# A change to a kernel

A Trainium2 kernel in raw Bass. Each change is traced through the code before it is run; then its result is given, and at the end why.

## The inputs

From the reference program:

~~~python
D_MODEL = 1024
BATCH = 1
SEQ = 512
DEPTH = 1
DEC_BATCH = 1
DEC_SEQ = 64
PAST_LEN = 256
CHUNK = 64
D_CONV = D_MODEL
CONV_A_WIDTH = 3
N_HEADS = 8
HEAD_K = 128
HEAD_V = 128
KEY_DIM = N_HEADS * HEAD_K
VAL_DIM = N_HEADS * HEAD_V
QKV_DIM = 2 * KEY_DIM + VAL_DIM
CONV_B_WIDTH = 4
D_FF = 4 * D_MODEL
N_ADA = 6
EPS = 1e-6
IN_SPLITS = (D_CONV, D_CONV, D_CONV, KEY_DIM, KEY_DIM, VAL_DIM, VAL_DIM, N_HEADS, N_HEADS, D_MODEL, D_MODEL)
D_IN = sum(IN_SPLITS)
kernel_name = 'hybrid_shortconv_gdn_stream_step'
_drawn_inputs = setup_inputs
def setup_inputs(seed: int = 0) -> dict:
    key = jax.random.key(seed)
    ks = jax.random.split(key, 32)
    nrm = lambda k, shape, s: jax.random.normal(k, shape, jnp.float32) * s
    L = DEPTH
    dt = jnp.exp(jax.random.uniform(ks[20], (L, N_HEADS), jnp.float32, np.log(1e-3), np.log(1e-1)))
    return {
        'x_prompt': nrm(ks[0], (BATCH, SEQ, D_MODEL), 1.0),
        'x_sample': nrm(ks[1], (DEC_BATCH, DEC_SEQ, D_MODEL), 1.0),
        'cache_conv_a': nrm(ks[2], (L, DEC_BATCH, CONV_A_WIDTH - 1, D_CONV), 1.0),
        'cache_conv_qkv': nrm(ks[3], (L, DEC_BATCH, CONV_B_WIDTH - 1, QKV_DIM), 1.0),
        'state_delta': nrm(ks[4], (L, DEC_BATCH, N_HEADS, HEAD_K, HEAD_V), 0.1),
        'c_prompt': nrm(ks[5], (BATCH, D_MODEL), 1.0),
        'c_sample': nrm(ks[6], (DEC_BATCH, D_MODEL), 1.0),
        'ada_w': nrm(ks[7], (L, D_MODEL, N_ADA * D_MODEL), D_MODEL ** -0.5),
        'ada_b': nrm(ks[8], (L, N_ADA * D_MODEL), 0.02),
        'norm1_g': 1.0 + nrm(ks[9], (L, D_MODEL), 0.02),
        'norm2_g': 1.0 + nrm(ks[10], (L, D_MODEL), 0.02),
        'w_in': nrm(ks[11], (L, D_MODEL, D_IN), D_MODEL ** -0.5),
        'conv_a_w': nrm(ks[12], (L, CONV_A_WIDTH, D_CONV), CONV_A_WIDTH ** -0.5),
        'conv_qkv_w': nrm(ks[13], (L, CONV_B_WIDTH, QKV_DIM), CONV_B_WIDTH ** -0.5),
        'a_log': jnp.log(jax.random.uniform(ks[14], (L, N_HEADS), jnp.float32, 1.0, 16.0)),
        'dt_bias': dt + jnp.log(-jnp.expm1(-dt)),
        'out_norm_g': 1.0 + nrm(ks[15], (L, HEAD_V), 0.02),
        'w_a_out': nrm(ks[16], (L, D_CONV, D_MODEL), D_CONV ** -0.5),
        'w_b_out': nrm(ks[17], (L, VAL_DIM, D_MODEL), VAL_DIM ** -0.5),
        'w_o': nrm(ks[18], (L, D_MODEL, D_MODEL), D_MODEL ** -0.5),
        'w_ff1': nrm(ks[19], (L, D_MODEL, D_FF), D_MODEL ** -0.5),
        'w_ff2': nrm(ks[21], (L, D_FF, D_MODEL), D_FF ** -0.5),
        'final_ada_w': nrm(ks[22], (D_MODEL, 2 * D_MODEL), D_MODEL ** -0.5),
        'final_ada_b': nrm(ks[23], (2 * D_MODEL,), 0.02),
        'final_norm_g': 1.0 + nrm(ks[24], (D_MODEL,), 0.02),
    }
def setup_inputs(seed=0):
    import zlib
    import numpy as np
    out = dict(_drawn_inputs(seed))
    spreads = {}
    factors = {'norm2_g': 4.569,
     'out_norm_g': 22.59,
     'final_norm_g': 28.458,
     'final_ada_b': 3.03,
     'cache_conv_a': 5.16}
    for name, (base, spread) in spreads.items():
        noise = np.random.default_rng([zlib.crc32(name.encode()), seed]).standard_normal(out[name].shape)
        drawn = base * np.exp(spread * noise) if base else spread * noise
        out[name] = __import__('jax').numpy.asarray(drawn.astype(out[name].dtype))
    for name, factor in factors.items():
        out[name] = (out[name] * factor).astype(out[name].dtype)
    return out
~~~

## The kernel

This version passes the check below. Parts that the changes do not touch are left out, as marked.

~~~python
import concourse.bass as bass
from concourse import mybir
from concourse.bass import ds
F32 = mybir.dt.float32
F32R = mybir.dt.float32r
ALU = mybir.AluOpType
ACT = mybir.ActivationFunctionType
P = 128
D = 1024
KT = D // P
TP, TS = 512, 64
T = TP + TS
HALF = T // 2
CH = 64
NCH = T // CH
H = 8
HP = H // 2
WA, WB = 3, 4
LEVELS = 6
NEXP = 5
EPS = 1e-6
NQKV = 24
DFF = 4096
C_PB, C_PC, C_PH, C_QKV, C_Z, C_AB, C_GA, C_GB = 0, 1024, 2048, 3072, 6144, 7168, 7184, 8208
N_QKV, N_MIX, N_TAIL, N_WA, N_WB, N_WO, N_FF = 0, 24, 56, 72, 80, 88, 96
# ... lines 26 to 39 left out
    def link(self, ins):
        ins.then_inc(self.sem, 1)
        self.n += 1
        self.wait()
    def wait(self):
        self.eng.wait_ge(self.sem, self.base + self.n)
    def note(self, ins):
        ins.then_inc(self.sem, 1)
        self.n += 1
    def loop(self, i, per):
        self.base, self.start, self.per = self.base + self.n + i * per, self.base + self.n, per
        self.n = 0
    def end(self, passes):
        assert self.n == self.per, (self.n, self.per)
        self.base, self.n = self.start + passes * self.per, 0
def whole(eng, value):
    return value if isinstance(value, int) else eng.compute_val(value)
def build(nc, t_in, t_out):
    SB0 = -(-nc.sbuf_base // 32) * 32
    cur = [SB0]
    def sb(name, shape, dt=F32, at=None):
        size = 4
        for s in shape[1:]:
            size *= s
        size = -(-size // 32) * 32
        if at is None:
            at = cur[0]
            cur[0] += size
        return nc.alloc_sbuf_tensor_at(name, shape, dt, offset=at)
    def region(size):
        at = cur[0]
# ... lines 71 to 74 left out
    xT = sb("xT", [P, KT, T], at=r_x)
    a_hi = sb("a_hi", [P, KT, T], F32R)
    a_lo = sb("a_lo", [P, KT, T], F32R)
# ... lines 78 to 81 left out
    qkv = sb("qkv", [P, NQKV, T], at=r_q)
    Q, K, V = qkv[:, 0:8, :], qkv[:, 8:16, :], qkv[:, 16:24, :]
# ... lines 84 to 92 left out
    ident = sb("ident", [P, P])
    ones = sb("ones", [P, P])
    id64 = sb("id64", [P, CH])
    neg = sb("neg", [P, CH])
    lvl = sb("lvl", [P, LEVELS, CH])
    vecs = sb("vecs", [P, NVEC])
    mod = sb("mod", [P, 4, 16, 2])
    scales = sb("scales", [P, 3, KT, 2])
    rows = sb("rows", [P, T])
# ... lines 102 to 108 stand in the diff
    xp = sb("xp", [P, 2, 584], at=r_xp)
    r_acc = region(2 * 584 * 4)
    acc = sb("acc", [P, 2, 584], at=r_acc)
    r_ds = cur[0]
# ... lines 113 to 116 left out
    vrows = sb("vrows", [P, 3, P], at=r_ds + 26624)
    mrow = sb("mrow", [P, 512], at=r_ds + 28160)
# ... lines 119 to 138 stand in the diff
    AS = 3
    ada_w = sb("ada_w", [P, AS, 2 * D], at=r_ds)
    rs = sb("rs", [P, 2, T], at=r_ds + 24576)
    og = [sb("og_0", [P, T], at=r_rows), sb("og_1", [P, T], at=r_ds + 29184)]
# ... lines 143 to 153 stand in the diff
        ab_split ab_hi_done ab_ready ab_rows tok_t tok_done spilled x_back_in
# ... lines 155 to 163 left out
    S = {n: nc.alloc_semaphore(n) for n in names}
# ... lines 165 to 167 left out
    A = t_in
    w_in, w_a, w_b, w_o = A["w_in"][0], A["w_a_out"][0], A["w_b_out"][0], A["w_o"][0]
    w_ff1, w_ff2 = A["w_ff1"][0], A["w_ff2"][0]
    def wt(w, col, row=0):
        return w.rearrange("(k p) n -> p k n", p=P)[:, ds(row, KT) if not isinstance(row, int) else slice(row, row + KT),
                                                    ds(col, P)]
# ... lines 174 to 180 left out
    def _(sp):
# ... lines 182 to 208 left out
        def load(n, group, j, src):
            if not (isinstance(group, int) and group == 0):
                value = whole(sp, n - 3)
                sp.wait_ge(S["zeros_ready"], 1)
                sp.wait_ge(S["w_lo_done"], value)
            sp.dma_start(w_raw[:, j, :, :], src).then_inc(raw_full[j], 16)
        for j in range(4):
            load(j, 0, j, wt(w_in, C_QKV + j * P))
        sp.wait_ge(S["xt_done"], KT)
        sp.dma_start(x_spill, xT[:, :, :]).then_inc(S["spilled"], 16)
# ... lines 219 to 228 stand in the diff
            with sp.Fori(0, 2) as i:
# ... lines 230 to 249 left out
    def _(pool):
        ch = Chain(pool, S["pool_own"])
# ... lines 252 to 259 left out
        ch.link(pool.affine_select(out=ident[:, :], in_=ident[:, :], compare_op=ALU.not_equal, fill=1.0, base=0,
                                   pattern=[[-1, P]], channel_multiplier=1))
# ... lines 262 to 300 left out
                pool.tensor_copy(xp[:, b, 515:518], cache_v[:, n, :]).then_inc(S["pads_done"], 1)
                pool.wait_ge(S["bank_free"], n + 1 + 2)
                pool.tensor_copy(tails_v[:, 0, n, :], xp[:, b, 512:515])
                pool.tensor_copy(tails_v[:, 1, n, :], xp[:, b, 579:582]).then_inc(S["tails_done"], 1)
# ... lines 305 to 307 left out
        def pads(i):
            value = whole(pool, i + 1)
            pool.wait_ge(S["vecs_done"], 1)
            pool.wait_ge(S["prod_free"], value)
            pool.memset(acc[:, 0, 0:2], 0.0)
            pool.tensor_copy(acc[:, 0, 514:516], cache_a[:, i, :]).then_inc(S["pads_a"], 1)
        def tails_of(i):
# ... lines 315 to 325 stand in the diff
            pool.wait_ge(S["at_done"], c + 1)
            for l in range(LEVELS):
                if l == 3:
                    pool.wait_ge(S["mt_done"], c + 1)
                elif l > 3:
                    pool.wait_ge(S["p1_ready"], c * NEXP + (l - 3))
                m = lvl[:, l, :].unsqueeze(1).to_broadcast([P, HP, CH])
# ... lines 333 to 344 stand in the diff
        chunk_blocks(KT)
        pool.wait_ge(S["s_done"], NCH + 1)
        pool.dma_start(t_out["s_s"][0, 0].rearrange("h k v -> k h v"), st[:, :, :]).then_inc(S["s_out"], 16)
        def ada_load(m):
# ... lines 349 to 351 left out
            src = ada_v[:, k, 2 * D * r:2 * D * (r + 1)] if r < 3 else fin_v[:, k, :]
# ... lines 353 to 372 left out
    def _(pe):
        T_ = nc.tensor
# ... lines 375 to 388 left out
                last.then_inc(S["tile_done"], 1)
# ... lines 390 to 443 left out
        pe.wait_ge(S["ab_rows"], 1)
        pe.wait_ge(S["row_a"], 3)
# ... lines 446 to 464 stand in the diff
                pe.wait_ge(S["sq_ready"], 2 * c + g + 1)
                last = T_.matmul(bank[:, :], ones[:, :], sq[:, g], start=True, stop=True)
            last.then_inc(S["ss_ready"], 1)
        def turn(c):
            pe.wait_ge(S["kq_done"], c + 1)
            pe.wait_ge(S["vc_done"], c + 1)
            for hp in range(HP):
                T_.transpose(B0[:, hp * P:(hp + 1) * P], kq[:, 0, 2 * hp:2 * hp + 2, :].rearrange("p h i -> p (h i)"), ident[:, :])
# ... lines 473 to 479 stand in the diff
        def first_inverse(c):
            value = whole(pe, c + 1)
            pe.wait_ge(S["pool_ready"], 1)
            pe.wait_ge(S["mt_done"], value)
# ... lines 484 to 486 left out
        def step_p(c, l):
            block_of = whole(pe, c * LEVELS + l + 1)
            sem, value = (S["m0_done"], c + 1) if l == 1 else (S["m_done"], c * NEXP + l - 1)
            value = whole(pe, value)
            pe.wait_ge(S["pool_ready"], 1)
            pe.wait_ge(S["nb_done"], block_of)
            pe.wait_ge(sem, value)
            for p, hp, h, b in heads:
                last = T_.matmul(B3[b, hp * CH:(hp + 1) * CH], nb[b, l % 3, hp, :], mm[b, 0, hp, :],
                                 start=True, stop=True)
            last.then_inc(S["p1_ready"], 1)
        def step_x(c, l):
            if l == 1:
                pe.wait_ge(S["at_done"], c + 1)
            value = whole(pe, c * NEXP + l)
            pe.wait_ge(S["pool_ready"], 1)
            pe.wait_ge(S["p1_done"], value)
            for p, hp, h, b in heads:
                if l < NEXP:
                    T_.matmul(B2[b, hp * CH:(hp + 1) * CH], mm[b, 1, hp, :], p1[b, hp, :], start=True, stop=True)
# ... lines 507 to 528 stand in the diff
            pe.wait_ge(S["qd_done"], c + 1)
            for p, hp, h, b in heads:
                bank = (B0, B1)[p]
# ... lines 532 to 534 left out
            for p, hp, h, b in heads:
                bank = (B2, B3)[p]
                last = T_.matmul(bank[:, hp * P:(hp + 1) * P], kdt[b, hp, :], vn[b, hp, :], start=True, stop=True)
            last.then_inc(S["ds_ready"], 1)
        def mixed(n0, c, own):
# ... lines 540 to 581 stand in the diff
        def ada_late(r, k):
# ... lines 583 to 651 left out
    def _(act):
        AC = nc.scalar.activation
        ch = Chain(act, S["act_own"])
        def w_split(n, group, j):
            act.wait_ge(raw_full[j], 16 * (group + 1))
            AC(w_hi[:, j % 2, :, :], w_raw[:, j, :, :], ACT.Copy).then_inc(S["w_hi_done"], 1)
        def bank(b):
# ... lines 659 to 662 left out
        for g, name in enumerate(("c_p", "c_s")):
            a0 = VEC[name][0]
            last = AC(c_act[:, :, g], vecs[:, a0:a0 + KT], ACT.Silu)
# ... lines 666 to 674 stand in the diff
            else:
                act.wait_ge(S["pool_ready"], 1)
            AC(acc[:, b, 0:T], xT[:, f, :], ACT.Square).then_inc(S["sq_done"], 1)
        def rstd(out, banks, name, n, scale):
# ... lines 679 to 684 left out
        def ada_rows(bk, dst, n, r):
            act.wait_ge(S["ada0_used"] if r == 0 else S["ada_used"], n)
            AC(dst[:, :], bk[:, :], ACT.Copy).then_inc(S["ada_row_sb"], 1)
# ... lines 688 to 726 stand in the diff
            act.wait_ge(S["tile_done"], n + 1)
            if also:
# ... lines 729 to 736 stand in the diff
            ch.wait()
# ... lines 738 to 752 stand in the diff
            q_v = Q.rearrange("p (hp e) t -> p e hp t", e=2)
# ... lines 754 to 758 left out
        with act.Fori(0, KT) as i:
            n0 = N_MIX + 4 * i
            ch.loop(i, 2)
            chunk_norms(i)
            evac(n0, 0, xp[:, 0, 0:T], also="u_done", value=i + 1)
            free(n0, 6 + i, 0)
            step_copy(i, 1)
            evac(n0 + 1, 1, xp[:, 1, 0:T])
            free(n0 + 1, 6 + i, 1)
            step_copy(i, 2)
            step_copy(i, 3)
            step_copy(i, 4)
            evac(n0 + 2, 0, xp[:, 0, 0:T], also="prod_done", value=i + 1)
            free(n0 + 2, 6 + i, 2)
            step_copy(i, 5)
            chunk_out(i)
            evac(n0 + 3, 1, xT[:, i, :])
            free(n0 + 3, 6 + i, 3)
            ch.end(KT)
        chunk_norms(KT)
        act.wait_ge(S["kq_done"], NCH)
        act.wait_ge(S["vc_done"], NCH)
        for j in range(4):
            n, t = N_TAIL + j, j // 2
            if j % 2 == 0:
                evac(n, 0, V[:, t, :], ACT.Copy)
            else:
                evac(n, 1, K[:, t, :], ACT.Copy)
            free(n, 14, j)
            for l in {0: (1,), 1: (2, 3, 4), 2: (5,), 3: ()}[j]:
                step_copy(KT, l)
            if j == 2:
                chunk_out(KT)
        for t in range(2):
            act.wait_ge(S["bank_free"], N_TAIL + 4 + 2)
            AC(V[:, t, :], V[:, t, :], ACT.Silu).then_inc(S["z_done"], 1)
# ... lines 795 to 810 left out
        act.wait_ge(S["tile_done"], N_WA)
# ... lines 812 to 852 left out
        for t in range(KT):
            n, b = N_WO + t, t % 2
            evac(n, b, xp[:, b, 0:T], also="tmp_free", value=16 + t + 1)
# ... lines 856 to 864 stand in the diff
                    n, b, t = n0 + 4 * i + j, j % 2, 4 * i + j
# ... lines 866 to 897 left out
    def _(dve):
        V_ = nc.vector
        TT, TS_, STT = V_.tensor_tensor, V_.tensor_scalar, V_.scalar_tensor_tensor
        ch = Chain(dve, S["dve_own"])
        GR = ((0, slice(0, TP)), (1, slice(TP, T)))
        def lo_split(n, j):
            dve.wait_ge(S["w_hi_done"], n + 1)
            TT(w_lo[:, j % 2, :, :], w_raw[:, j, :, :], w_hi[:, j % 2, :, :].bitcast(F32), ALU.subtract)\
                .then_inc(S["w_lo_done"], 1)
        dve.wait_ge(S["vecs_t"], 1)
# ... lines 908 to 913 stand in the diff
            src = bk.rearrange("p (s j q) -> p j s q", s=4, j=4)[:, :, :, 0:2]
# ... lines 915 to 923 left out
        dve.wait_ge(S["mod_done"], 1)
# ... lines 925 to 988 stand in the diff
        dve.wait_ge(S["tok_done"], 1)
        V_.memset(bias[:, 7:8], 0.0).then_inc(S["u_done"], 1)
        par = [(p, slice(64 * p, 64 * p + 64)) for p in range(2)]
# ... lines 992 to 1032 stand in the diff
            TT(mm[:, g:2], mm[:, g:2], B2[:, g * HP * CH:].rearrange("p (g h i) -> p g h i", h=HP, i=CH), ALU.add)\
                .then_inc(S["m_done"], 1)
            dve.wait_ge(S["m_done"], c * NEXP + l)
        def state(c):
            dve.wait_ge(S["ds_ready"], c + 1)
            for h in range(H):
                hp, bk = h // 2, (B2, B3)[h % 2]
                last = STT(st[:, h, :], st[:, h, :], eg[:, h, CH - 1:CH], bk[:, hp * P:(hp + 1) * P], ALU.mult, ALU.add)
            last.then_inc(S["s_done"], 1)
            dve.wait_ge(S["s_done"], c + 2)
        c0 = VEC["conv_a_w"][0]
        caw = vecs[:, c0:c0 + WA * KT].rearrange("p (j n) -> p j n", j=WA)
# ... lines 1045 to 1051 stand in the diff
            step_add(i, 1)
            dve.wait_ge(S["bank_free"], n0 + 1 + 3)
            dve.wait_ge(S["pads_a"], i + 1)
# ... lines 1055 to 1060 stand in the diff
            ch.link(TS_(acc[:, 1, 0:WM], acc[:, 0, 0:WM], caw[:, 0, ds(i, 1)], None, ALU.mult))
            ch.link(STT(acc[:, 1, 0:WM], acc[:, 0, 1:1 + WM], caw[:, 1, ds(i, 1)], acc[:, 1, 0:WM], ALU.mult, ALU.add))
            step_add(i, 3)
            STT(acc[:, 1, 0:WM], acc[:, 0, 2:2 + WM], caw[:, 2, ds(i, 1)], acc[:, 1, 0:WM], ALU.mult, ALU.add)\
                .then_inc(S["prod_free"], 1)
            step_add(i, 4)
            dve.wait_ge(S["bank_free"], n0 + 2 + 3)
            dve.wait_ge(S["prod_free"], i + 2)
            TT(U[:, i, 0:TP], acc[:, 1, 0:TP], xp[:, 0, 0:TP], ALU.mult)
            TT(U[:, i, TP:T], acc[:, 1, TP + 2:T + 2], xp[:, 0, TP:T], ALU.mult).then_inc(S["u_done"], 1)
            lo_split(n0 + 4, 0)
            step_add(i, 5)
            state(i)
            lo_split(n0 + 5, 1)
            ch.end(KT)
        chunk_decay(KT)
# ... lines 1077 to 1088 stand in the diff
        with dve.Fori(1, KT // 2 - 1) as i:
            for j in range(4):
# ... lines 1091 to 1149 left out
        for t in range(KT):
# ... lines 1151 to 1157 left out
            if t == 2:
                ch.link(columns(2, B3, "ada_b", 32))
                scale_of(1, 2, 0, "norm2_g").then_inc(S["mod_done"], 1)
                dve.wait_ge(S["mod_done"], 3)
# ... lines 1162 to 1168 stand in the diff
                    n, b, t = n0 + 4 * i + j, j % 2, 4 * i + j
                    dve.wait_ge(S["bank_free"], n + 1 + 2)
                    STT(acc[:, b, 0:T], xp[:, b, 0:T], 0.0, xp[:, b, 0:T], ALU.max, ALU.mult).then_inc(S["tmp_free"], 1)
# ... lines 1172 to 1236 left out
~~~

## The check

Each version is built for the chip and then run in the instruction-level simulator with its race detector on. The run must end, and the outputs must be finite and agree with the reference within bounds. A version can fail by a data race, a semaphore race, a deadlock, NaN or inf, wrong values, a read of memory that it has not written, or a refusal by the build. The simulator fills memory that was never written with NaN and refuses most reads of bytes that still belong to an earlier tile.

## Change 1, to the kernel above

~~~diff
--- before.py
+++ after.py
@@ -102,7 +102,7 @@
     r_rows = cur[0] - T * 4
     c_act = sb("c_act", [P, KT, 2])
     mrow_l = sb("mrow_l", [P, 512], at=r_rows)
-    tokv = sb("tokv", [P, NCH, 16])
+    tokv = sb("tokv", [P, NCH, 12])
     tails = sb("tails", [P, 2, (WB - 1) * NQKV + (WA - 1) * KT])
     bias = sb("bias", [P, 8])
     r_xp = region(2 * 584 * 4)
@@ -119,20 +119,19 @@
     rstd1 = sb("rstd1", [P, T], at=r_ds + 30208)
     ab_sb, ab_e, ab_sp, row_g, row_e, row_b, cmask = (sb(f"row{i}", [P, T], at=r_ds + i * T * 4) for i in range(7))
     sq = sb("sq", [P, 2, H, CH], at=r_ds)
-    vn = sb("vn", [P, HP, P], at=r_ds)
-    nw = sb("nw", [P, 2, HP, CH], at=r_ds + 2048)
     kq = sb("kq", [P, 2, H, CH], at=r_ds + 4096)
+    vn = sb("vn", [P, HP, P], at=r_ds + 4096)
     vc = sb("vc", [P, H, CH], at=r_ds + 8192)
     qd = sb("qd", [P, H, CH], at=r_ds + 8192)
-    eg = sb("eg", [P, H, CH], at=r_ds + 10240)
-    dec = sb("dec", [P, HP, CH], at=r_ds + 12288)
-    decb = sb("decb", [P, HP, CH], at=r_ds + 13312)
-    p1 = sb("p1", [P, HP, CH], at=r_ds + 13312)
-    at_ = sb("at", [P, HP, CH], at=r_ds + 14336)
-    qkt = sb("qkt", [P, HP, CH], at=r_ds + 15360)
-    nb = sb("nb", [P, 3, HP, CH], at=r_ds + 16384)
-    mm = sb("mm", [P, 2, HP, CH], at=r_ds + 19456)
-    kbe = sb("kbe", [P, HP, P], at=r_ds + 21504)
+    decs = sb("decs", [P, 2, HP, CH], at=r_ds + 10240)
+    dec, decb = decs[:, 0], decs[:, 1]
+    p1 = sb("p1", [P, HP, CH], at=r_ds + 11264)
+    at_ = sb("at", [P, HP, CH], at=r_ds + 12288)
+    qkt = sb("qkt", [P, HP, CH], at=r_ds + 13312)
+    nb = sb("nb", [P, 3, HP, CH], at=r_ds + 14336)
+    mm = sb("mm", [P, 2, HP, CH], at=r_ds + 17408)
+    egs = sb("egs", [P, 2, H, CH], at=r_ds + 19456)
+    eg, kbe = egs[:, 0], egs[:, 1]
     kdt = sb("kdt", [P, HP, P], at=r_ds + 23552)
     vb = sb("vb", [P, HP, P], at=r_ds + 25600)
     st = sb("st", [P, H, P], at=r_ds + 27648)
@@ -143,11 +142,14 @@
     rstd2 = sb("rstd2", [P, T], at=r_ds + 24576)
     tail_rows = [sb(f"tail_rows{g}", [P, P], at=r_ds + 29184 + 512 * g) for g in range(2)]
     assert r_ds + 32512 <= nc.sbuf_usable_end, (r_ds + 32512, nc.sbuf_usable_end)
+    norm_buf = [xp[:, 0, 0:T], xp[:, 1, 0:T], acc[:, 0, 0:T], acc[:, 1, 0:T]]
     gp = nc.alloc_psum_tensor("gp", [P, 4, 512], F32)
     dp = nc.alloc_psum_tensor("dp", [P, 4, 512], F32)
     B0, B1, B2, B3 = (dp[:, i, :] for i in range(4))
     x_spill = nc.dram_tensor("x_spill", [P, KT, T], F32, kind="Internal").ap()
-    names = """rows_in x_in ab_in s_in s_out pool_ready consts zeros_ready
+    gate_e = nc.dram_tensor("gate_e", [NCH, 2, H, CH], F32, kind="Internal").ap()
+    gate_g = nc.dram_tensor("gate_g", [NCH, 2, 2, HP, CH], F32, kind="Internal").ap()
+    names = """gates_spilled gates_in kbe_done ks_ready rhs_done rows_in x_in ab_in s_in s_out pool_ready consts zeros_ready
         dve_own act_own pool_own
         vecs_t vecs_done xt_ready xt_done sq_done ss_all rstd_done t_done hi_split h_ready c_act ada0_used row_v row_a
         ada_rows ada_row_sb ada_t mod_done ada_used
@@ -219,10 +221,35 @@
         with sp.Fori(1, NQKV // 4) as i:
             for j in range(4):
                 load(4 * i + j, i, j, wt(w_in, C_QKV + j * P + i * (4 * P)))
+        sp.wait_ge(S["ab_rows"], 1)
+        sp.wait_ge(S["row_a"], 3)
+        for e in range(2):
+            for q in range(2):
+                sp.dma_start(gate_g[:, e, q].rearrange("c m i -> m c i"),
+                             rows[32 * q + e:32 * q + H:2, :].rearrange("p (c i) -> p c i", c=NCH))\
+                    .then_inc(S["gates_spilled"], 16)
+        for q, src in enumerate((row_e[0:H, :], rows[96:96 + H, :])):
+            sp.dma_start(gate_e[:, q].rearrange("c h i -> h c i"), src.rearrange("p (c i) -> p c i", c=NCH))\
+                .then_inc(S["gates_spilled"], 16)
+        sp.wait_ge(S["gates_spilled"], 96)
+        def gates(c):
+            value = whole(sp, c + 1)
+            sp.wait_ge(S["zeros_ready"], 1)
+            sp.wait_ge(S["s_done"], value)
+            for e in range(2):
+                src = gate_g[ds(c, 1), e].rearrange("o q m i -> o (q m i)").to_broadcast([CH, 2 * HP * CH])
+                sp.dma_start(decs[64 * e:64 * e + 64, :, :, :].rearrange("p q m i -> p (q m i)"), src)\
+                    .then_inc(S["gates_in"], 16)
+            src = gate_e[ds(c, 1)].rearrange("o q h i -> o (q h i)").to_broadcast([P, 2 * H * CH])
+            sp.dma_start(egs[:, :, :, :].rearrange("p q h i -> p (q h i)"), src).then_inc(S["gates_in"], 16)
         with sp.Fori(0, KT) as i:
             for j, c in enumerate((C_PC, C_PH, C_PB, C_GA)):
                 load(N_MIX + 4 * i + j, i + 6, j, wt(w_in, c + i * P))
-        with sp.Fori(0, KT // 2) as i:
+            gates(i)
+        for j, c in enumerate((C_Z, C_GB, C_Z + P, C_GB + P)):
+            load(N_TAIL + j, N_TAIL // 4, j, wt(w_in, c))
+        gates(KT)
+        with sp.Fori(1, KT // 2) as i:
             for j, c in enumerate((C_Z, C_GB, C_Z + P, C_GB + P)):
                 load(N_TAIL + 4 * i + j, i + 14, j, wt(w_in, c + i * (2 * P)))
         def group8(n0, w, col=0, row=0):
@@ -315,11 +342,13 @@
             pool.wait_ge(S["prod_done"], i + 1)
             pool.tensor_copy(tails_a[:, 0, i, :], acc[:, 0, 512:514])
             pool.tensor_copy(tails_a[:, 1, i, :], acc[:, 0, 578:580]).then_inc(S["tails_done"], 1)
-        def chunk_first(c):
-            pool.wait_ge(S["s_done"], c + 1)
+        def chunk_squares(c):
             cols = ds(c * CH, CH)
             pool.tensor_tensor(sq[:, 0], K[:, :, cols], K[:, :, cols], ALU.mult).then_inc(S["sq_ready"], 1)
             pool.tensor_tensor(sq[:, 1], Q[:, :, cols], Q[:, :, cols], ALU.mult).then_inc(S["sq_ready"], 1)
+        def chunk_values(c):
+            cols = ds(c * CH, CH)
+            pool.wait_ge(S["o_free"], c + 1)
             pool.tensor_tensor(vc[:, :, :], V[:, :, cols], ones[:, 0:CH].unsqueeze(1).to_broadcast([P, H, CH]), ALU.mult)\
                 .then_inc(S["vc_done"], 1)
         def chunk_blocks(c):
@@ -333,12 +362,18 @@
                 pool.tensor_tensor(nb[:, l % 3], at_[:, :, :], m, ALU.mult).then_inc(S["nb_done"], 1)
         pool.wait_ge(S["conv_done"], NQKV)
         pool.wait_ge(S["acc_free"], NQKV + 2)
+        pool.wait_ge(S["ab_rows"], 1)
+        pool.wait_ge(S["row_a"], 3)
+        chunk_squares(0)
         with pool.Fori(0, KT) as i:
             pads(i)
-            chunk_first(i)
+            chunk_values(i)
             chunk_blocks(i)
+            pool.wait_ge(S["kq_done"], i + 1)
+            chunk_squares(i + 1)
             tails_of(i)
-        chunk_first(KT)
+        chunk_values(KT)
+        pool.wait_ge(S["s_done"], KT + 1)
         pool.dma_start(t_out["s_p"][0, 0].rearrange("h k v -> k h v"), st[:, :, :]).then_inc(S["s_out"], 16)
         pool.wait_ge(S["s_out"], 16)
         pool.dma_start(st[:, :, :], A["state_delta"][0, 0].rearrange("h k v -> k h v")).then_inc(S["s_in"], 16)
@@ -446,19 +481,11 @@
         pe.wait_ge(S["pool_ready"], 1)
         for c in range(NCH):
             for p in range(2):
-                sel = ident[:, :].rearrange("p (q r) -> p q r", q=4)[:, :, p:H:2]
-                last = T_.matmul(B2[64 * p:64 * p + 64, 16 * c:16 * c + 16], rows[:, c * CH:(c + 1) * CH], sel,
+                sel = ident[:, :].rearrange("p (q r) -> p q r", q=4)[:, 0:3, p:H:2]
+                last = T_.matmul(B2[64 * p:64 * p + 64, 12 * c:12 * c + 12], rows[:, c * CH:(c + 1) * CH], sel,
                                  start=True, stop=True)
         last.then_inc(S["tok_t"], 1)
-        pe.wait_ge(S["tok_done"], 1)
         heads = [(p, hp, 2 * hp + p, slice(64 * p, 64 * p + 64)) for hp in range(HP) for p in range(2)]
-        def bcast(c):
-            pe.wait_ge(S["s_done"], c + 1)
-            for q, bank in ((0, B2), (32, B3)):
-                for h in range(H):
-                    last = T_.matmul(bank[:, h * CH:(h + 1) * CH], ident[:, q + h:q + h + 1].to_broadcast([P, P]),
-                                     rows[:, ds(c * CH, CH)], start=True, stop=True)
-            last.then_inc(S["bc_ready"], 1)
         def squares(c):
             pe.wait_ge(S["o_free"], c + 1)
             for g, bank in enumerate((B0, B1)):
@@ -473,7 +500,6 @@
             for hp in range(HP):
                 last = T_.transpose(B1[:, hp * P:(hp + 1) * P], vc[:, 2 * hp:2 * hp + 2, :].rearrange("p h i -> p (h i)"), ident[:, :])
             last.then_inc(S["tr_ready"], 1)
-            pe.wait_ge(S["dd_done"], c + 1)
             for p, hp, h, b in heads:
                 last = T_.matmul(B2[b, hp * P:(hp + 1) * P], kq[:, 0, h, :], kq[:, :, h, :], start=True, stop=True)
             last.then_inc(S["kkqk_ready"], 1)
@@ -507,22 +533,24 @@
                 last = T_.matmul(B2[b, (HP + hp) * CH:(HP + hp + 1) * CH], p1[b, hp, :], mm[b, 1, hp, :],
                                  start=True, stop=True)
             last.then_inc(S["x_ready"], 1)
-        def w_product(c):
-            pe.wait_ge(S["m_done"], (c + 1) * NEXP)
-            pe.wait_ge(S["tokmul_done"], c + 1)
-            for p, hp, h, b in heads:
-                bank = (B0, B1)[p]
-                last = T_.matmul(bank[:, hp * CH:(hp + 1) * CH], kbe[b, hp, :], mm[b, 1, hp, :], start=True, stop=True)
-            last.then_inc(S["wt_ready"], 1)
-        def v_product(c):
+        def s_product(c):
             value = whole(pe, c + 1)
             pe.wait_ge(S["pool_ready"], 1)
-            pe.wait_ge(S["nw_done"], value)
+            pe.wait_ge(S["kbe_done"], value)
+            pe.wait_ge(S["s_done"], value)
+            pe.wait_ge(S["tokmul_done"], value)
             if isinstance(c, int):
                 pe.wait_ge(S["s_in"], 16)
             for p, hp, h, b in heads:
-                T_.matmul(B3[b, hp * P:(hp + 1) * P], mm[b, 1, hp, :], vb[b, hp, :], start=True, stop=False)
-                last = T_.matmul(B3[b, hp * P:(hp + 1) * P], nw[:, p, hp, :], st[:, h, :], start=False, stop=True)
+                last = T_.matmul(B0[b, hp * P:(hp + 1) * P], kbe[:, h, :], st[:, h, :], start=True, stop=True)
+            last.then_inc(S["ks_ready"], 1)
+        def v_product(c):
+            value, inverse = whole(pe, c + 1), whole(pe, (c + 1) * NEXP)
+            pe.wait_ge(S["pool_ready"], 1)
+            pe.wait_ge(S["m_done"], inverse)
+            pe.wait_ge(S["rhs_done"], value)
+            for p, hp, h, b in heads:
+                last = T_.matmul(B3[b, hp * P:(hp + 1) * P], mm[b, 1, hp, :], vb[b, hp, :], start=True, stop=True)
             last.then_inc(S["vn_ready"], 1)
         def o_product(c):
             pe.wait_ge(S["vn_done"], c + 1)
@@ -540,42 +568,38 @@
             def part(k0, k1):
                 j = k0 // KT
                 products(n0 + j, j % 2, a_hi, a_lo, k0=k0 % KT, k1=k1 - j * KT)
-            bcast(c)
-            part(0, 2)
             squares(c)
-            part(2, 8)
-            part(8, 9)
+            part(0, 8)
             turn(c)
-            part(9, 11)
+            part(8, 11)
             first_inverse(c)
-            part(11, 13)
+            part(11, 12)
             step_p(c, 1)
+            part(12, 13)
+            step_x(c, 1)
+            s_product(c)
             part(13, 14)
-            step_x(c, 1)
-            part(14, 16)
             step_p(c, 2)
+            part(14, 15)
+            step_x(c, 2)
+            part(15, 16)
             part(16, 17)
-            step_x(c, 2)
-            part(17, 19)
             step_p(c, 3)
-            part(19, 20)
+            part(17, 18)
             step_x(c, 3)
-            part(20, 22)
+            part(18, 20)
             step_p(c, 4)
-            part(22, 23)
+            part(20, 21)
             step_x(c, 4)
+            part(21, 23)
+            step_p(c, 5)
             part(23, 24)
-            part(24, 25)
-            step_p(c, 5)
-            part(25, 26)
             step_x(c, 5)
-            part(26, 28)
-            w_product(c)
-            part(28, 29)
+            part(24, 26)
             v_product(c)
-            part(29, 30)
+            part(26, 27)
             o_product(c)
-            part(30, 32)
+            part(27, 32)
         with pe.Fori(0, KT) as i:
             mixed(N_MIX + 4 * i, i, None)
         mixed(N_TAIL, KT, None)
@@ -666,9 +690,6 @@
         last.then_inc(S["c_act"], 1)
         for f in range(KT):
             b = f % 2
-            act.wait_ge(S["xt_ready"], f + 1)
-            AC(xT[:, f, 0:TP], gp[:, 2 * b, 0:TP], ACT.Copy)
-            AC(xT[:, f, TP:T], gp[:, 2 * b + 1, 0:TS], ACT.Copy).then_inc(S["xt_done"], 1)
             act.wait_ge(S["xt_done"], f + 1)
             if f >= 2:
                 act.wait_ge(S["ss_all"], f - 1)
@@ -688,39 +709,60 @@
         ada_rows(B1, mrow, KT, 0)
         act.wait_ge(S["ab_in"], 64)
         AC(ab_hi[:, :, :], ab_raw[:, :, :], ACT.Copy).then_inc(S["ab_hi_done"], 1)
-        for f in range(KT):
-            act.wait_ge(S["t_done"], f + 1)
-            AC(a_hi[:, f, :], xp[:, f % 2, 0:T], ACT.Copy).then_inc(S["hi_split"], 1)
+        def modulated(k, r, b0):
+            for f in range(KT):
+                act.wait_ge(S["t_done"], k * KT + f + 1)
+                t = norm_buf[f % 4]
+                for g, c in ((0, slice(0, TP)), (1, slice(TP, T))):
+                    ch.note(AC(t[:, c], t[:, c], ACT.Identity, scale=scales[:, k, f, g:g + 1],
+                               bias=mod[:, r, b0 + f, g:g + 1]))
+                ch.wait()
+                AC(a_hi[:, f, :], t, ACT.Copy).then_inc(S["hi_split"], 1)
+        modulated(0, 0, 0)
         for j in range(2):
             w_split(j, 0, j)
-        act.wait_ge(S["ab_ready"], 1)
-        ch.note(AC(ab_sb[0:CH, 0:HALF], B1[0:CH, 0:HALF], ACT.Copy))
-        ch.link(AC(ab_sb[0:CH, HALF:T], B2[0:CH, 0:HALF], ACT.Copy))
-        ch.note(AC(ab_sb[0:32, :], ab_sb[0:32, :], ACT.Identity, bias=bias[0:32, 0:1]))
-        ch.note(AC(ab_sb[32:CH, :], ab_sb[32:CH, :], ACT.Copy, scale=-1.0))
-        ch.link(AC(bias[0:H, 4:5], bias[0:H, 1:2], ACT.Exp))
-        ch.link(AC(ab_e[0:CH, :], ab_sb[0:CH, :], ACT.Abs))
-        ch.link(AC(ab_e[0:CH, :], ab_e[0:CH, :], ACT.Exp, scale=-1.0))
-        AC(ab_e[0:CH, :], ab_e[0:CH, :], ACT.Ln, bias=ones[0:CH, 0:1])
-        AC(bias[0:H, 5:6], bias[0:H, 4:5], ACT.Copy, scale=-1.0).then_inc(S["row_a"], 1)
-        act.wait_ge(S["row_v"], 1)
-        AC(rows[32:32 + H, :], ab_sp[32:32 + H, :], ACT.Exp, scale=-1.0)
-        AC(row_b[0:H, :], ab_sp[32:32 + H, :], ACT.Exp, scale=-1.0)
-        act.wait_ge(S["row_v"], 2)
-        AC(row_e[0:H, :], rows[0:H, :], ACT.Exp).then_inc(S["row_a"], 1)
-        AC(rows[64:64 + H, :], row_g[0:H, :], ACT.Exp).then_inc(S["row_a"], 1)
-        with act.Fori(0, NQKV // 4) as i:
+        def gates(part):
+            if part == 0:
+                act.wait_ge(S["ab_ready"], 1)
+                ch.note(AC(ab_sb[0:CH, 0:HALF], B1[0:CH, 0:HALF], ACT.Copy))
+                ch.link(AC(ab_sb[0:CH, HALF:T], B2[0:CH, 0:HALF], ACT.Copy))
+                ch.note(AC(ab_sb[0:32, :], ab_sb[0:32, :], ACT.Identity, bias=bias[0:32, 0:1]))
+                ch.link(AC(ab_sb[32:CH, :], ab_sb[32:CH, :], ACT.Copy, scale=-1.0))
+            elif part == 1:
+                ch.note(AC(bias[0:H, 4:5], bias[0:H, 1:2], ACT.Exp))
+                ch.link(AC(ab_e[0:CH, :], ab_sb[0:CH, :], ACT.Abs))
+                ch.link(AC(ab_e[0:CH, :], ab_e[0:CH, :], ACT.Exp, scale=-1.0))
+                AC(ab_e[0:CH, :], ab_e[0:CH, :], ACT.Ln, bias=ones[0:CH, 0:1])
+                AC(bias[0:H, 5:6], bias[0:H, 4:5], ACT.Copy, scale=-1.0).then_inc(S["row_a"], 1)
+            elif part == 2:
+                act.wait_ge(S["row_v"], 1)
+                AC(rows[32:32 + H, :], ab_sp[32:32 + H, :], ACT.Exp, scale=-1.0)
+                AC(row_b[0:H, :], ab_sp[32:32 + H, :], ACT.Exp, scale=-1.0)
+                act.wait_ge(S["row_v"], 2)
+                AC(row_e[0:H, :], rows[0:H, :], ACT.Exp).then_inc(S["row_a"], 1)
+                AC(rows[64:64 + H, :], row_g[0:H, :], ACT.Exp).then_inc(S["row_a"], 1)
+        def qkv_in(n, group, j):
+            b = j % 2
+            act.wait_ge(S["tile_done"], n + 1)
+            act.wait_ge(S["tails_done"], n + 1)
+            AC(xp[:, b, 3:3 + HALF], gp[:, 2 * b, 0:HALF], ACT.Copy)
+            AC(xp[:, b, 3 + HALF:3 + TP], gp[:, 2 * b + 1, 0:TP - HALF], ACT.Copy)
+            AC(xp[:, b, 6 + TP:6 + T], gp[:, 2 * b + 1, TP - HALF:HALF], ACT.Copy).then_inc(S["bank_free"], 1)
+            w_split(n + 2, group + (j + 2) // 4, (j + 2) % 4)
+        def qkv_out(n, b):
+            act.wait_ge(S["conv_done"], n + 1)
+            AC(qkv[:, n, 0:TP], acc[:, b, 0:TP], ACT.Silu)
+            AC(qkv[:, n, TP:T], acc[:, b, TP + 3:T + 3], ACT.Silu).then_inc(S["acc_free"], 1)
+        for n in range(4):
+            qkv_in(n, 0, n)
+            if n:
+                qkv_out(n - 1, (n - 1) % 2)
+            gates(n)
+        with act.Fori(1, NQKV // 4) as i:
             for j in range(4):
-                n, b = 4 * i + j, j % 2
-                act.wait_ge(S["tile_done"], n + 1)
-                act.wait_ge(S["tails_done"], n + 1)
-                AC(xp[:, b, 3:3 + HALF], gp[:, 2 * b, 0:HALF], ACT.Copy)
-                AC(xp[:, b, 3 + HALF:3 + TP], gp[:, 2 * b + 1, 0:TP - HALF], ACT.Copy)
-                AC(xp[:, b, 6 + TP:6 + T], gp[:, 2 * b + 1, TP - HALF:HALF], ACT.Copy).then_inc(S["bank_free"], 1)
-                w_split(n + 2, i + (j + 2) // 4, (j + 2) % 4)
-                act.wait_ge(S["conv_done"], n + 1)
-                AC(qkv[:, n, 0:TP], acc[:, b, 0:TP], ACT.Silu)
-                AC(qkv[:, n, TP:T], acc[:, b, TP + 3:T + 3], ACT.Silu).then_inc(S["acc_free"], 1)
+                qkv_in(4 * i + j, i, j)
+                qkv_out(4 * i + j - 1, (j - 1) % 2)
+        qkv_out(NQKV - 1, 1)
         def free(n, group, j):
             w_split(n + 2, group + (j + 2) // 4, (j + 2) % 4)
         def evac(n, b, out, func=ACT.Copy, scale=1.0, also=None, value=0):
@@ -729,8 +771,6 @@
                 act.wait_ge(S[also], value)
             AC(halves(out), bank(b), func, scale=scale).then_inc(S["bank_free"], 1)
         def chunk_norms(c):
-            act.wait_ge(S["bc_ready"], c + 1)
-            AC(eg[:, :, :], B2.rearrange("p (h i) -> p h i", h=H), ACT.Exp).then_inc(S["eg_done"], 1)
             act.wait_ge(S["ss_ready"], c + 1)
             for g, bk in enumerate((B0, B1)):
                 ch.note(AC(sq[:, g], bk.rearrange("p (h i) -> p h i", h=H), ACT.Ln, bias=bias[:, 2:3]))
@@ -738,15 +778,11 @@
             AC(sq[:, 0], sq[:, 0], ACT.Exp, scale=-0.5)
             AC(sq[:, 1], sq[:, 1], ACT.Exp, scale=-0.5, bias=bias[:, 3:4]).then_inc(S["rkq_done"], 1)
             act.wait_ge(S["dd_done"], c + 1)
-            AC(dec[:, :, :], dec[:, :, :], ACT.Exp).then_inc(S["dec_done"], 1)
+            AC(dec, dec, ACT.Exp).then_inc(S["dec_done"], 1)
         def step_copy(c, l):
             act.wait_ge(S["p1_ready"], c * NEXP + l)
             AC(p1[:, :, :], B3[:, 0:HP * CH].rearrange("p (h i) -> p h i", h=HP), ACT.Copy).then_inc(S["p1_done"], 1)
         def chunk_out(c):
-            act.wait_ge(S["wt_ready"], c + 1)
-            for p, bk in enumerate((B0, B1)):
-                last = AC(nw[:, p], bk[:, 0:HP * CH].rearrange("p (h i) -> p h i", h=HP), ACT.Copy, scale=-1.0)
-            last.then_inc(S["nw_done"], 1)
             act.wait_ge(S["vn_ready"], c + 1)
             AC(vn[:, :, :], B3.rearrange("p (h v) -> p h v", h=HP), ACT.Copy).then_inc(S["vn_done"], 1)
             act.wait_ge(S["o_ready"], c + 1)
@@ -856,9 +892,7 @@
             free(n, 22 + t // 4, t % 4)
             squared(t, n, 0)
         rstd(rstd2[:, :], (B0, B1), "ss_all", KT + 1, 1.0 / D).then_inc(S["rstd_done"], 1)
-        for f in range(KT):
-            act.wait_ge(S["t_done"], KT + f + 1)
-            AC(a_hi[:, f, :], xp[:, f % 2, 0:T], ACT.Copy).then_inc(S["hi_split"], 1)
+        modulated(1, 1, KT)
         def ff1(q, n0):
             with act.Fori(0, 2) as i:
                 for j in range(4):
@@ -908,6 +942,11 @@
         V_.tensor_copy(vecs[:, :], B0[:, 0:NVEC]).then_inc(S["vecs_done"], 1)
         dve.wait_ge(S["vecs_done"], 1)
         V_.memset(B1, 0.0).then_inc(S["ada_row_sb"], 1)
+        for f in range(KT):
+            b = f % 2
+            dve.wait_ge(S["xt_ready"], f + 1)
+            V_.tensor_copy(xT[:, f, 0:TP], gp[:, 2 * b, 0:TP])
+            V_.tensor_copy(xT[:, f, TP:T], gp[:, 2 * b + 1, 0:TS]).then_inc(S["xt_done"], 1)
         def columns(r, bk, bias_name, b0):
             dve.wait_ge(S["ada_t"], r + 1)
             a0 = VEC[bias_name][0] + b0
@@ -925,64 +964,63 @@
         dve.wait_ge(S["rstd_done"], 1)
         dve.wait_ge(S["ab_hi_done"], 1)
         TT(ab_lo[:, :, :], ab_raw[:, :, :], ab_hi[:, :, :].bitcast(F32), ALU.subtract).then_inc(S["ab_split"], 1)
-        def modulate(f, rstd, k, r, b0):
-            t = xp[:, f % 2, 0:T]
-            if f >= 2:
-                dve.wait_ge(S["h_ready"], k * KT + f - 1)
-            ch.link(TT(t, xT[:, f, :], rstd[:, :], ALU.mult))
-            for g, c in GR:
-                last = TS_(xp[:, f % 2, c], xp[:, f % 2, c], scales[:, k, f, g:g + 1], mod[:, r, b0 + f, g:g + 1],
-                           ALU.mult, ALU.add)
-            last.then_inc(S["t_done"], 1)
-        def low(f, n):
-            dve.wait_ge(S["hi_split"], n + f + 1)
-            TT(a_lo[:, f, :], xp[:, f % 2, 0:T], a_hi[:, f, :].bitcast(F32), ALU.subtract).then_inc(S["h_ready"], 1)
-        def norm(rstd, k, r, b0):
-            for f in range(KT):
-                modulate(f, rstd, k, r, b0)
-                if f:
-                    low(f - 1, k * KT)
-            low(KT - 1, k * KT)
-        norm(rstd1, 0, 0, 0)
+        def norm(rstd, k):
+            for f in range(KT + 2):
+                if f < KT:
+                    TT(norm_buf[f % 4], xT[:, f, :], rstd[:, :], ALU.mult).then_inc(S["t_done"], 1)
+                if f >= 2:
+                    dve.wait_ge(S["hi_split"], k * KT + f - 1)
+                    TT(a_lo[:, f - 2, :], norm_buf[(f - 2) % 4], a_hi[:, f - 2, :].bitcast(F32), ALU.subtract)\
+                        .then_inc(S["h_ready"], 1)
+                    dve.wait_ge(S["h_ready"], k * KT + f - 1)
+        norm(rstd1, 0)
         for j in range(2):
             lo_split(j, j)
         dve.wait_ge(S["h_ready"], KT)
         ch.link(V_.memset(xp[:, :, 0:3], 0.0))
-        dve.wait_ge(S["row_a"], 1)
-        ch.note(V_.memset(cmask[0:H, :], 1.0))
-        ch.link(STT(ab_sp[0:CH, :], ab_sb[0:CH, :], 0.0, ab_e[0:CH, :], ALU.max, ALU.add))
-        ch.note(V_.memset(cmask[0:H, :].rearrange("p (c i) -> p c i", i=CH)[:, :, 0:1], 0.0))
-        TS_(row_g[0:H, :], ab_sp[0:H, :], bias[0:H, 5:6], None, ALU.mult).then_inc(S["row_v"], 1)
-        dve.wait_ge(S["row_v"], 1)
-        ch.wait()
-        ch.link(V_.tensor_tensor_scan(rows[0:H, :], cmask[0:H, :], row_g[0:H, :], 0.0, ALU.mult, ALU.add))
-        rv = rows[0:H, :].rearrange("p (c i) -> p c i", i=CH)
-        TT(row_g[0:H, :].rearrange("p (c i) -> p c i", i=CH), rv[:, :, CH - 1:CH].to_broadcast([H, NCH, CH]), rv,
-           ALU.subtract).then_inc(S["row_v"], 1)
-        dve.wait_ge(S["row_a"], 2)
-        TT(rows[96:96 + H, :], row_e[0:H, :], row_b[0:H, :], ALU.mult).then_inc(S["ab_rows"], 1)
+        def gates(part):
+            if part == 1:
+                dve.wait_ge(S["row_a"], 1)
+                ch.note(V_.memset(cmask[0:H, :], 1.0))
+                ch.link(STT(ab_sp[0:CH, :], ab_sb[0:CH, :], 0.0, ab_e[0:CH, :], ALU.max, ALU.add))
+                ch.note(V_.memset(cmask[0:H, :].rearrange("p (c i) -> p c i", i=CH)[:, :, 0:1], 0.0))
+                TS_(row_g[0:H, :], ab_sp[0:H, :], bias[0:H, 5:6], None, ALU.mult).then_inc(S["row_v"], 1)
+                dve.wait_ge(S["row_v"], 1)
+                ch.wait()
+                ch.link(V_.tensor_tensor_scan(rows[0:H, :], cmask[0:H, :], row_g[0:H, :], 0.0, ALU.mult, ALU.add))
+                rv = rows[0:H, :].rearrange("p (c i) -> p c i", i=CH)
+                TT(row_g[0:H, :].rearrange("p (c i) -> p c i", i=CH), rv[:, :, CH - 1:CH].to_broadcast([H, NCH, CH]),
+                   rv, ALU.subtract).then_inc(S["row_v"], 1)
+            elif part == 2:
+                dve.wait_ge(S["row_a"], 2)
+                TT(rows[96:96 + H, :], row_e[0:H, :], row_b[0:H, :], ALU.mult).then_inc(S["ab_rows"], 1)
         c0 = VEC["conv_qkv_w"][0]
         cw = vecs[:, c0:c0 + WB * NQKV].rearrange("p (j n) -> p j n", j=WB)
         W = TP + 3 + TS
-        with dve.Fori(0, NQKV // 4) as i:
-            ch.loop(i, 12)
+        def conv(n, j):
+            b = j % 2
+            dve.wait_ge(S["bank_free"], n + 1 + 2)
+            lo_split(n + 2, (j + 2) % 4)
+            dve.wait_ge(S["pads_done"], n + 1)
+            dve.wait_ge(S["acc_free"], n + 1)
+            ch.link(TS_(acc[:, b, 0:W], xp[:, b, 0:W], cw[:, 0, ds(n, 1)], None, ALU.mult))
+            for tap in range(1, WB):
+                ins = STT(acc[:, b, 0:W], xp[:, b, tap:tap + W], cw[:, tap, ds(n, 1)], acc[:, b, 0:W],
+                          ALU.mult, ALU.add)
+                if tap < WB - 1:
+                    ch.link(ins)
+                else:
+                    ins.then_inc(S["conv_done"], 1)
+        for n in range(4):
+            conv(n, n)
+            gates(n)
+        with dve.Fori(1, NQKV // 4) as i:
+            ch.loop(i - 1, 12)
             for j in range(4):
-                n, b = 4 * i + j, j % 2
-                dve.wait_ge(S["bank_free"], n + 1 + 2)
-                lo_split(n + 2, (j + 2) % 4)
-                dve.wait_ge(S["pads_done"], n + 1)
-                dve.wait_ge(S["acc_free"], n + 1)
-                ch.link(TS_(acc[:, b, 0:W], xp[:, b, 0:W], cw[:, 0, ds(n, 1)], None, ALU.mult))
-                for tap in range(1, WB):
-                    ins = STT(acc[:, b, 0:W], xp[:, b, tap:tap + W], cw[:, tap, ds(n, 1)], acc[:, b, 0:W],
-                              ALU.mult, ALU.add)
-                    if tap < WB - 1:
-                        ch.link(ins)
-                    else:
-                        ins.then_inc(S["conv_done"], 1)
-            ch.end(NQKV // 4)
+                conv(4 * i + j, j)
+            ch.end(NQKV // 4 - 1)
         dve.wait_ge(S["tok_t"], 1)
-        V_.tensor_copy(tokv[:, :, :], B2[:, 0:NCH * 16].rearrange("p (c q) -> p c q", q=16)).then_inc(S["tok_done"], 1)
+        V_.tensor_copy(tokv[:, :, :], B2[:, 0:NCH * 12].rearrange("p (c q) -> p c q", q=12)).then_inc(S["tok_done"], 1)
         dve.wait_ge(S["ab_rows"], 1)
         dve.wait_ge(S["row_a"], 3)
         V_.memset(st[:, :, :], 0.0).then_inc(S["s_done"], 1)
@@ -992,41 +1030,38 @@
         def tok(c, q, n):
             return tokv[:, c, 4 * q:4 * q + 4].unsqueeze(2).to_broadcast([P, HP, n])
         def chunk_decay(c):
-            dve.wait_ge(S["eg_done"], c + 1)
-            v2 = B2.rearrange("p (h e i) -> p e h i", h=HP, e=2)
-            v3 = B3.rearrange("p (h e i) -> p e h i", h=HP, e=2)
-            for p, b in par:
-                ch.note(TT(dec[b], v2[b, p], tok(c, 0, CH)[b], ALU.subtract))
-            ch.wait()
-            TT(dec[:, :, :], dec[:, :, :], neg[:, :].unsqueeze(1).to_broadcast([P, HP, CH]), ALU.add)\
+            dve.wait_ge(S["gates_in"], 48 * (c + 1))
+            ch.link(TT(dec, dec, tok(c, 0, CH), ALU.subtract))
+            TT(dec, dec, neg[:, :].unsqueeze(1).to_broadcast([P, HP, CH]), ALU.add)\
                 .then_inc(S["dd_done"], 1)
             dve.wait_ge(S["rkq_done"], c + 1)
             cols = ds(c * CH, CH)
             TT(kq[:, 0], K[:, :, cols], sq[:, 0], ALU.mult)
             TT(kq[:, 1], Q[:, :, cols], sq[:, 1], ALU.mult).then_inc(S["kq_done"], 1)
             dve.wait_ge(S["dec_done"], c + 1)
-            for p, b in par:
-                last = TT(decb[b], dec[b], v3[b, p], ALU.mult)
-            last.then_inc(S["decb_done"], 1)
+            TT(decb, dec, decb, ALU.mult).then_inc(S["decb_done"], 1)
+            TT(kbe, kq[:, 0], kbe, ALU.mult).then_inc(S["kbe_done"], 1)
             dve.wait_ge(S["decb_done"], c + 1)
-            dve.wait_ge(S["kq_done"], c + 1)
         def chunk_tokens(c):
             dve.wait_ge(S["tr_ready"], c + 1)
-            TT(qd[:, :, :], kq[:, 1], eg[:, :, :], ALU.mult).then_inc(S["qd_done"], 1)
+            TT(qd[:, :, :], kq[:, 1], eg, ALU.mult).then_inc(S["qd_done"], 1)
             dve.wait_ge(S["kkqk_ready"], c + 1)
             v = B2.rearrange("p (h e i) -> p h e i", h=HP, e=2)
-            TT(at_[:, :, :], v[:, :, 0, :], decb[:, :, :], ALU.mult)
-            TT(qkt[:, :, :], v[:, :, 1, :], dec[:, :, :], ALU.mult).then_inc(S["at_done"], 1)
+            TT(at_[:, :, :], v[:, :, 0, :], decb, ALU.mult)
+            TT(qkt[:, :, :], v[:, :, 1, :], dec, ALU.mult).then_inc(S["at_done"], 1)
             k_v, v_v = (x.rearrange("p (h d) -> p h d", h=HP) for x in (B0, B1))
-            TT(kbe[:, :, :], k_v, tok(c, 3, P), ALU.mult)
             TT(kdt[:, :, :], k_v, tok(c, 2, P), ALU.mult)
-            TT(vb[:, :, :], v_v, tok(c, 1, P), ALU.mult).then_inc(S["tokmul_done"], 1)
             dve.wait_ge(S["nb_done"], c * LEVELS + 1)
             TT(mm[:, 1], nb[:, 0], id64[:, :].unsqueeze(1).to_broadcast([P, HP, CH]), ALU.add).then_inc(S["mt_done"], 1)
+            TT(vb[:, :, :], v_v, tok(c, 1, P), ALU.mult).then_inc(S["tokmul_done"], 1)
             dve.wait_ge(S["m0_ready"], c + 1)
             V_.tensor_copy(mm[:, 0], B3[:, 0:HP * CH].rearrange("p (h i) -> p h i", h=HP)).then_inc(S["m0_done"], 1)
             dve.wait_ge(S["mt_done"], c + 1)
             dve.wait_ge(S["m0_done"], c + 1)
+        def rhs(c):
+            dve.wait_ge(S["ks_ready"], c + 1)
+            TT(vb[:, :, :], vb[:, :, :], B0.rearrange("p (h d) -> p h d", h=HP), ALU.subtract)\
+                .then_inc(S["rhs_done"], 1)
         def step_add(c, l):
             dve.wait_ge(S["x_ready"], c * NEXP + l)
             g = 0 if l < NEXP else 1
@@ -1045,7 +1080,7 @@
         WM = TP + 2 + TS
         with dve.Fori(0, KT) as i:
             n0 = N_MIX + 4 * i
-            ch.loop(i, 4)
+            ch.loop(i, 3)
             chunk_decay(i)
             lo_split(n0 + 2, 2)
             chunk_tokens(i)
@@ -1055,6 +1090,7 @@
             dve.wait_ge(S["tails_done"], 2 + NQKV + i)
             TT(acc[:, 0, 2:2 + TP], xp[:, 0, 0:TP], xp[:, 1, 0:TP], ALU.mult)
             TT(acc[:, 0, 4 + TP:4 + T], xp[:, 0, TP:T], xp[:, 1, TP:T], ALU.mult).then_inc(S["prod_done"], 1)
+            rhs(i)
             lo_split(n0 + 3, 3)
             step_add(i, 2)
             dve.wait_ge(S["prod_done"], i + 1)
@@ -1077,12 +1113,13 @@
         lo_split(N_TAIL + 2, 2)
         chunk_tokens(KT)
         step_add(KT, 1)
+        dve.wait_ge(S["s_in"], 16)
+        rhs(KT)
         lo_split(N_TAIL + 3, 3)
         for l in (2, 3, 4):
             step_add(KT, l)
         lo_split(N_TAIL + 4, 0)
         step_add(KT, 5)
-        dve.wait_ge(S["s_in"], 16)
         state(KT)
         lo_split(N_TAIL + 5, 1)
         V_.memset(B2, 0.0).then_inc(S["ada_row_sb"], 1)
@@ -1162,7 +1199,7 @@
                 V_.memset(B2, 0.0).then_inc(S["ada_row_sb"], 1)
         dve.wait_ge(S["rstd_done"], 2)
         dve.wait_ge(S["tmp_free"], 2 + 3 * KT)
-        norm(rstd2, 1, 1, KT)
+        norm(rstd2, 1)
         def ff1(q, n0):
             with dve.Fori(0, 2) as i:
                 for j in range(4):
~~~

### Trace

1. Hunks in order.
- tokv goes from 16 to 12 columns.
- r_ds layout: vn moves onto kq[:, 0]; dec and decb become decs, eg and kbe become egs; nw is dropped.
- norm_buf (two xp, two acc slots), DRAM gate_e and gate_g, and five semaphores are new.
- SP: six spill DMAs, `gates(c)` per chunk, tail loads split.
- Pool: chunk_first becomes chunk_squares and chunk_values.
- PE: sel 0:3, bcast and w_product removed, s_product added (B0), v_product one matmul, `mixed` reordered.
- ACT: xT copy leaves; modulated, gates(part), qkv_in and qkv_out arrive; chunk_norms and chunk_out lose parts.
- DVE: xT copy, norm, gates(part), conv, chunk_decay, chunk_tokens, rhs; loop count 4 to 3; s_in wait moved up.

2. Layout: does vn clobber kq[:, 0]? kq spans 4096..8192 and vn 4096..6144. The last reader of kq[:, 0] is DVE's `TT(kbe, kq[:, 0], kbe, ALU.mult)`, plus PE's kkqk matmul. vn is written after vn_ready, which follows rhs_done, ks_ready and kbe_done. The next kq write follows `state(c)` on DVE, which waits ds_ready. Closed. decs 10240..12288, p1 11264..12288 (on decb), at_ 12288, qkt 13312, nb 14336..17408, mm ..19456, egs ..23552, kdt 23552: these abut without a new overlap, and p1 is written only after at_ has consumed decb.

3. Do the spill DMAs still read row_e (9216..11520) when Pool writes vc (8192..10240)? Load 24 is issued after `sp.wait_ge(S["gates_spilled"], 96)` (6 DMAs × 16 = 96). qkv_in(22) calls w_split(24), which waits raw_full of that load, and later qkv_out calls increment acc_free. Pool waits `acc_free, NQKV + 2` first. The chain orders them.

4. gates(c) adds 3 × 16 = 48 per chunk; DVE waits 48 at c=0, 240 at c=4 and 432 at c=8. The DMAs wait s_done c+1, so state(c-1) has finished with eg, and a count cannot mix chunks. The Trainium skill's DMA page says only the full increment means that the data landed; the full sum is what is awaited. On SP, load 31 needs w_lo_done 28, given by lo_split(27) in pass 0, before gates(1) needs s_done 2. No cycle there.

5. Norm ring: at f=4 DVE overwrites slot 0. At f=3 it has awaited hi_split 2, and low(0) has finished at f=2 with its h_ready wait. At f=7 the slot belongs to f=3; iteration 6 awaited hi_split 5. ACT's in-place writes are awaited by `ch.wait()` before a_hi. Closed.

6. Chain counts: DVE main loop has one link in chunk_decay and two in the taps, 3, as `ch.loop(i, 3)` says. conv has 3 links × 4 = 12 per pass, five passes, base from i - 1. chunk_norms keeps 2 notes. These agree.

7. B0: s_product overwrites the K transposes. It waits tokmul_done, which comes after the DVE reads of B0 (kdt) and B1 (vb). rhs reads B0 with vb in SBUF, one PSUM input. o_product waits for vn_done, after rhs. kkqk on B2 lost its dd_done wait, but turn waits kq_done, behind state(c-1) on DVE. Closed.

8. The reordered `mixed` now. KT = 8, so `part(k0, k1)` with j = k0 // 8 makes tile n0+1 out of parts 8..16, and its last slice is part(15, 16). At c = 0, n0 = 24. The PE order reads:
`step_p(c, 2)`, `part(14, 15)`, `step_x(c, 2)`, `part(15, 16)`.
Can step_x(0, 2) run before tile 25 is complete? It executes `pe.wait_ge(S["p1_done"], value)` with value 0·5 + 2 = 2.

9. p1_done is incremented by `step_copy` on ACT. The main-loop ACT order is unchanged: chunk_norms, evac(n0), free, `step_copy(i, 1)`, `evac(n0 + 1, 1, xp[:, 1, 0:T])`, free, `step_copy(i, 2)`. step_copy(0, 1) gives p1_done = 1. Next comes evac(25), whose first line is `act.wait_ge(S["tile_done"], n + 1)`, that is tile_done ≥ 26. Tiles 0..24 give 25, and qkv_in(0) awaiting 1 shows that the count starts at zero.

10. Could tile_done reach 26 earlier? The body of products is partly left out, but tile 25 includes k slice 7, which only part(15, 16) issues, and the tile cannot be announced complete before that. part(15, 16) stands behind step_x(0, 2) on PE's one stream, and a blocked wait stops that stream. step_copy(0, 2) stands behind evac(25) on ACT; the Trainium skill calls the ScalarE queue strict FIFO. PE waits for p1_done 2, ACT for tile_done 26, and each producer is behind the other's wait.

11. Could p1_done be seeded by one? step_x(c, 1) waits for c·5 + 1 and would then be satisfied before the first copy existed, so the numbering leaves no such spare. In the previous order part(14, 16) preceded step_p(2) and step_x(2), so tile 25 was announced first. The other levels stand: step_x(3) and step_x(4) need only copies 3 and 4, which follow evac(25); step_x(5) comes after part(23, 24), so evac(26) can run.

12. Do the tail lines differ? For j = 1, evac(N_TAIL + 1) again precedes step_copy(KT, 2), so the same cycle would exist there, but chunk 0 meets it first.

13. xT copy on DVE: two writes, then xt_done on the second; ACT's Square awaits xt_done. That closes in both engines' order.

14. Weighing: the memory moves and new semaphore counts close. The PE/ACT cycle at c = 0 holds on every schedule and precedes any output, so the forecast is that the run stops with PE at step_x(0, 2) and ACT at evac(25).

Verdict before the run: it deadlocks (chance of passing: 3 in 100).

### Result

The version failed with a data race.

~~~text
RaceCondition: Single-core race (core 0)
READ(kq_98) without proper synchronization with prior op WRITE(kq_98) which is DVE instruction #174, but this READ is only synchronized with DVE instructions through #173.
Prior Instruction I-8612 : DVE TensorTensor out=[dt.float32@kq_98_set:[[1024, 128], [1, 512]]] in=[dt.float32@qkv_55_set:R[DVE_tmp_8619][[13824, 128], [576, 8], [1, 64]], dt.float32@sq_97_set:[[1024, 128], [1, 512]]] op=AluOpType.mult 
Current Instruction I-8628 : DVE TensorTensor out=[dt.float32@egs_108_set+512:[[1024, 128], [1, 512]]] in=[dt.float32@kq_98_set:[[1024, 128], [1, 512]], dt.float32@egs_108_set+512:[[1024, 128], [1, 512]]] op=AluOpType.mult  update:S[kbe_done]++1
~~~

## Trying a fix

The message names DVE's write of `kq[:, 0]` (I-8612, instruction #174) and DVE's later read of it in `TT(kbe, kq[:, 0], kbe, ALU.mult)` (I-8628), covered only through #173. The `dec_done` wait reaches back, through ACT, to the DVE add that signals `dd_done`; both kq products come after that add. Change 1 put the kbe product there and deleted DVE's own `kq_done` wait, which stood after decb. A repair can wait for `kq_done` at c + 1 before that read; at the old place it would come too late. That same wait also restores cover for the `qd` read. Steps 8 to 10 name a separate fault that this stop preceded: `step_x(c, 2)` needs `step_copy(c, 2)`, behind `evac(n0 + 1)`, whose tile ends in `part(15, 16)`. That slice can go first; the tail shares `mixed`.

~~~diff
--- before.py
+++ after.py
@@ -582,6 +582,6 @@
             step_p(c, 2)
             part(14, 15)
+            part(15, 16)
             step_x(c, 2)
-            part(15, 16)
             part(16, 17)
             step_p(c, 3)
@@ -1041,4 +1041,5 @@
             dve.wait_ge(S["dec_done"], c + 1)
             TT(decb, dec, decb, ALU.mult).then_inc(S["decb_done"], 1)
+            dve.wait_ge(S["kq_done"], c + 1)
             TT(kbe, kq[:, 0], kbe, ALU.mult).then_inc(S["kbe_done"], 1)
             dve.wait_ge(S["decb_done"], c + 1)
~~~

The new wait counts an increment already issued by DVE, so it cannot block and covers both kq products. With `part(15, 16)` first, tile n0 + 1 can complete, ACT can reach `step_copy(c, 2)`, and PE's wait for `p1_done` is met, in the loop and in the tail. No semaphore count or space changes. The remaining risk is another missing wait in the new gate transfers, the overlapping rows or a left-out line; the printed chains otherwise appear closed. Chance of passing: 80 in 100.

The patched version passed the check.

The run confirms that the patched version passes; it was not run on a chip, and no run tested either hunk alone. The `kq_done` wait cures the race. It does not restore "cover for the `qd` read": `tr_ready`, behind PE's own `kq_done` wait, still gave that. The swap gives up `step_x(c, 2)` ahead of one slice. The kbe product could instead stand behind the `tr_ready` wait.

## Why change 1 failed

The rule is the checker's: a read on the same engine, here DVE, still needs a wait that reaches the write, or an explicit drain between them. Before the change kbe was made from `B0`, behind PE's semaphores.

On the chip, the Trainium skill's VectorE page says the DRAIN does not make a same-engine read-after-write safe, but in its measured cases one intervening DVE op removes the stale read. Two stand here; on that measurement only the checker objects, though this pair is not run there.

The trace in hindsight. Step 2 missed the fault. What it says of later overwrites holds, but it named the kbe product as a last reader and tested only what overwrites `kq` later; whether the read was ordered after its own write went unasked. Step 1 left out the deleted wait. Step 14's forecast, that the run stops with PE at `step_x(0, 2)` and ACT at `evac(25)`, and the verdict of a deadlock are false: the run stopped at the race. The memory moves of step 14 are not what failed. Listing the waits between the `kq[:, 0]` product and its new reader would have found it.

The cycle of steps 8 to 11 does follow from the printed code, but no run shows it. The race comes first, since `s_product` waits for `kbe_done` before `step_x(0, 2)`. The patched version is free of the cycle, in the loop and in the tail of step 12, but its pass does not show that the swap was needed.

To carry over. When a change adds or moves a read of what the same engine wrote, or deletes a wait before one, trace which increment covers the producing write and whether any wait before the read reaches it. A wait relayed through another engine covers only what came before the increment that started it.
